# A change to a kernel

A Trainium2 kernel in raw Bass. Each change is traced through the code before it is run; then its result is given, and at the end why.

## The inputs

From the reference program:

~~~python
D_MODEL = 1024
BATCH = 1
SEQ = 256
DEPTH = 1
N_META = 16
CONV_W = D_MODEL // 2
CONV_GROUPS = 8
LRU_W = D_MODEL // 2
LRU_HEADS = 8
D_MIX = CONV_W + LRU_W
D_IN = 2 * CONV_W + 2 * LRU_W
CONV_K = 31
LRU_CONV_K = 4
RG_C = 8.0
N_EXPERTS = 32
TOP_K = 4
D_EXPERT = D_MODEL
SWIGLU_ALPHA = 1.702
SWIGLU_LIMIT = 7.0
NORM_EPS = 1e-6
LN_EPS = 1e-5
kernel_name = "hymba_conformer_rglru_moe_block"
_drawn_inputs = setup_inputs
def setup_inputs(seed: int = 0) -> dict:
    key = jax.random.key(seed)
    ks = jax.random.split(key, 24)
    f32 = jnp.float32
    L = DEPTH
    nrm = lambda k, shape, fan_in: jax.random.normal(k, shape, f32) * (fan_in ** -0.5)
    small = lambda k, shape, s=0.02: jax.random.normal(k, shape, f32) * s
    blk = LRU_W // LRU_HEADS
    u = jax.random.uniform(ks[14], (L, LRU_W), f32, 0.9, 0.999)
    a0 = u ** (1.0 / RG_C)
    lam = jnp.log(a0) - jnp.log1p(-a0)
    return {
        "x": jax.random.normal(ks[0], (BATCH, SEQ, D_MODEL), f32),
        "meta_tokens": jax.random.normal(ks[1], (N_META, D_MODEL), f32),
        "g_mix": 1.0 + small(ks[2], (L, D_MODEL)),
        "w_in": nrm(ks[3], (L, D_MODEL, D_IN), D_MODEL),
        "conv_dw_w": nrm(ks[4], (L, CONV_K, CONV_W), CONV_K),
        "conv_dw_b": small(ks[5], (L, CONV_W)),
        "conv_ln_g": 1.0 + small(ks[6], (L, CONV_W)),
        "conv_ln_b": small(ks[7], (L, CONV_W)),
        "lru_conv_w": nrm(ks[8], (L, LRU_CONV_K, LRU_W), LRU_CONV_K),
        "lru_conv_b": small(ks[9], (L, LRU_W)),
        "lru_wa": nrm(ks[10], (L, LRU_HEADS, blk, blk), blk),
        "lru_ba": small(ks[11], (L, LRU_W)),
        "lru_wx": nrm(ks[12], (L, LRU_HEADS, blk, blk), blk),
        "lru_bx": small(ks[13], (L, LRU_W)),
        "lru_lambda": lam,
        "w_out": nrm(ks[15], (L, D_MIX, D_MODEL), D_MIX),
        "g_ffn": 1.0 + small(ks[16], (L, D_MODEL)),
        "w_router": nrm(ks[17], (L, D_MODEL, N_EXPERTS), D_MODEL),
        "b_router": small(ks[18], (L, N_EXPERTS), 0.01),
        "w_gate_up": nrm(ks[19], (L, N_EXPERTS, D_MODEL, 2 * D_EXPERT), D_MODEL),
        "b_gate_up": small(ks[20], (L, N_EXPERTS, 2 * D_EXPERT)),
        "w_down": nrm(ks[21], (L, N_EXPERTS, D_EXPERT, D_MODEL), D_EXPERT),
        "b_down": small(ks[22], (L, N_EXPERTS, D_MODEL)),
        "g_final": 1.0 + small(ks[23], (D_MODEL,)),
    }
def setup_inputs(seed=0):
    import zlib
    import numpy as np
    out = dict(_drawn_inputs(seed))
    spreads = {}
    factors = {'lru_ba': 14.985, 'lru_bx': 10.75, 'b_gate_up': 5.563, 'b_down': 6.398, 'g_final': 8.45}
    for name, (base, spread) in spreads.items():
        noise = np.random.default_rng([zlib.crc32(name.encode()), seed]).standard_normal(out[name].shape)
        drawn = base * np.exp(spread * noise) if base else spread * noise
        out[name] = __import__('jax').numpy.asarray(drawn.astype(out[name].dtype))
    for name, factor in factors.items():
        out[name] = (out[name] * factor).astype(out[name].dtype)
    return out
~~~

## The kernel

This version passes the check below. Parts that the changes do not touch are left out, as marked.

~~~python
import concourse.bass as bass
from concourse import mybir
from concourse.alu_op_type import AluOpType as ALU
from contextlib import ExitStack
import numpy as np
f32 = mybir.dt.float32
bf16 = mybir.dt.bfloat16
i32 = mybir.dt.int32
ACT = mybir.ActivationFunctionType
AX = mybir.AxisListType
P = 128
D = 1024
KD = D // P
META = 16
SEQ = 256
T = META + SEQ
TT = SEQ // P
CW = 512
CC = CW // P
TAPS = 31
POOL_TAPS = (9, 10, 10, 11)
PROD = 4
LTAPS = 4
NE = 32
TOPK = 4
F2 = 2 * D
SLOTS = 64
EXTRA = SEQ // SLOTS - 1
CAND = EXTRA * NE
XCOLS = 16
ITEMS = NE + XCOLS
TURN = 10
LIST = 7
FINE = 6
NEG_EPS, LN_EPS = 1e-6, 1e-5
V_CW, V_CB, V_LG, V_LB, V_LW, V_LCB, V_BA, V_BX = 0, 31, 32, 33, 34, 38, 39, 40
NV = 41
NG = 2 * KD
GP = 4
PK = KD // GP
C_ID, C_TRI, C_SLOT = 0, P, 2 * P
C_TRI96 = 3 * P
C_RR = C_TRI96 + CAND
C_THRB = C_RR + P
C_SEL = C_THRB + P
C_IOTA = C_SEL + NE + 1
C_EID = C_IOTA + XCOLS
C_THRC = C_EID + 1
C_COLS = C_THRC + 1
# ... lines 50 to 64 left out
    return c
def build(nc, x, meta, g_mix, w_in, cdw, cdb, clg, clb, lcw, lcb, lwa, lba, lwx, lbx, lam,
          w_out, g_ffn, w_router, b_router, w_gu, b_gu, w_dn, b_dn, g_final, const, out):
    ctx = ExitStack()
    with ctx:
        def sb(name, cols, dt=f32):
            return ctx.enter_context(nc.sbuf_tensor(name, [P, cols], dt))
        def sem(name):
            return ctx.enter_context(nc.semaphore(name))
        gu_ring = ctx.enter_context(nc.sbuf_tensor("gu_ring", [P, 2, KD, F2], f32))
        dn_odd = ctx.enter_context(nc.sbuf_tensor("dn_odd", [P, KD // 2, D], f32))
        dn_ring = ctx.enter_context(nc.sbuf_tensor("dn_ring", [P, KD, D], f32))
        xh = ctx.enter_context(nc.sbuf_tensor("xh", [P, TT, D], f32))
        reg2 = sb("reg2", KD * T)
        reg3 = sb("reg3", KD * T)
        reg4 = sb("reg4", CC * 302 + T + CC * SEQ + SEQ)
        bgu = sb("bgu", 512)
        tails = sb("tails", 512)
        cst = sb("cst", C_COLS)
        ones = sb("ones", P)
        ones_b, tri_b = sb("ones_b", P, bf16), sb("tri_b", P, bf16)
        colv = sb("colv", CC * NV + NG)
        wr = ctx.enter_context(nc.sbuf_tensor("wr", [P, KD, NE], f32))
        tiny = sb("tiny", 112)
        gffn = sb("gffn", KD)
        ident = cst[:, C_ID:C_ID + P]
        tri = cst[:, C_TRI:C_TRI + P]
        slot_no = cst[:, C_SLOT:C_SLOT + P]
        uT = reg2[:, :].rearrange("p (k t) -> p k t", k=KD)
        xT = reg3[:, :].rearrange("p (k t) -> p k t", k=KD)
        scr = gu_ring[:, 0, 0:4, :].rearrange("p a b -> p (a b)")
        o = 2 * F2
        rx = scr[:, o:o + CC * 275].rearrange("p (c t) -> p c t", c=CC)
        o += CC * 275
        lru = []
        for _ in range(5):
            lru.append(scr[:, o:o + CC * T].rearrange("p (c t) -> p c t", c=CC))
            o += CC * T
            if len(lru) == 2:
                o = 0
        rg, lu, ltau, li, lr = lru
        metah = gu_ring[0:META, 1, KD - 1, 0:D]
        vrow = gu_ring[0:NV, 1, KD - 2, 0:CW]
        grow = gu_ring[0:NG, 1, KD - 2, CW:CW + P]
        o = 0
        gpad = reg4[:, o:o + CC * 302].rearrange("p (c t) -> p c t", c=CC)
        o += CC * 302
        sig = reg4[:, o:o + T]
        o += T
        yc = reg4[:, o:o + CC * SEQ].rearrange("p (c t) -> p c t", c=CC)
        o += CC * SEQ
        lnr = reg4[:, o:o + SEQ]
        lnsq = gpad[:, :, 0:SEQ]
        bdiag = xh[:, 0, :].rearrange("p (c n) -> p c n", c=2 * CC)
        dg = yc[:, 0, :].rearrange("p (t n) -> p t n", t=TT)
        prod = xh[:, 1, :].rearrange("p (i t) -> p i t", i=PROD)
        lamc = tiny[:, 32:36]
        dgm = yc[0:META, 1, 0:META]
        hsq = reg4[:, 0:4 * SEQ].rearrange("p (d t) -> p d t", d=4)
        xn = xh
        hT = reg2[:, 0:KD * SEQ].rearrange("p (d t) -> p d t", d=KD)
        o = 0
        xgT = reg3[:, 0:512].rearrange("p (k s) -> p k s", k=KD)
        xgn = reg3[:, 512:1024]
        xglu = reg3[:, 1024:1536]
        sigm = reg3[:, 1536:2048]
        lin = reg4[:, 0:512]
        actv = lin
        actT = reg4[:, 512:1024]
        yv = reg4[:, 1024:1536]
        gT = reg4[:, 1536:1792]
        onehot = reg4[:, 1792:1920].rearrange("p (t s) -> p t s", t=TT)
        wonehot = reg4[:, 1920:2176].rearrange("p (t s) -> p t s", t=TT)
        tabs = reg4[:, 2176:]
        o = 0
        def small(n):
            nonlocal o
            o += n
            return tabs[:, o - n:o]
        post = small(TT * ITEMS).rearrange("p (t e) -> p t e", t=TT)
        gatet = small(TT * ITEMS).rearrange("p (t e) -> p t e", t=TT)
        selt = small(ITEMS)
        selb = small(SLOTS)
        qi = small(XCOLS + 1).bitcast(i32)
        rt = reg4[:, 0:1024]
        o = 0
        def rsmall(n):
            nonlocal o
            o += n
            return rt[:, o - n:o]
        def two(a, n):
            return a.rearrange("p (t e) -> p t e", t=TT)
        lg = two(rsmall(TT * NE), NE)
        mx = two(rsmall(TT * 8), 8)
        gt = two(rsmall(TT * NE), NE)
        eq = two(rsmall(TT * NE), NE)
        ceq = two(rsmall(TT * NE), NE)
        ex = two(rsmall(TT * NE), NE)
        cnt = two(rsmall(TT), 1)
        den = two(rsmall(TT), 1)
        mask = two(rsmall(TT * NE // 2).bitcast(bf16), NE)
        brow = tiny[:, 48:48 + NE]
        lgT = reg4[:, 1024:1024 + SEQ]
        fx = tiny[:, 36:38]
        sel96 = tiny[0:CAND, 80:80 + XCOLS]
        sel32 = tiny[0:NE, 96:96 + XCOLS]
        top32 = slice(3 * NE, P)
        sel32b = tiny[top32, 96:96 + XCOLS]
        postT = tails[0:NE, 0:SEQ]
        gateT = wr[:, :, :].rearrange("p k e -> p (k e)")
        eps_col, ln_eps = tiny[:, 46:47], tiny[:, 47:48]
        one_col, minus_one = tiny[:, 39:40], tiny[:, 7:8]
        ssq = tiny[:, 0:3]
        rstd = tiny[:, 3:6]
        sp2 = tiny[:, 8:12]
        hba, hbx = tiny[:, 40:44], tiny[:, 24:28]
        spt = [tiny[:, 12 + 4 * i:16 + 4 * i] for i in range(4)]
        std2, rstd2 = tiny[:, 28:30], tiny[:, 30:32]
        ssq3, rstd3 = tiny[:, 40:44], tiny[:, 44:46]
        gfin = reg2[:, 0:D]
        outb = gu_ring[:, 1, 2, :].rearrange("p (t d) -> p t d", t=TT)
        sqb = gu_ring[:, 1, 3, :].rearrange("p (t d) -> p t d", t=TT)
        bank = [ctx.enter_context(nc.psum_tensor(f"bank{i}", [P, 512], f32)) for i in range(8)]
# ... lines 188 to 191 left out
        def tap_sum(c, i):
            return bank[4 + c][:, SEQ * i:SEQ * (i + 1)]
        def hacc(d):
            return bank[d % 4][:, SEQ * (d // 4):SEQ * (d // 4 + 1)]
        def col(v, c):
            return colv[:, c * NV + v:c * NV + v + 1]
        def gcol(k):
            return colv[:, CC * NV + k:CC * NV + k + 1]
# ... lines 200 to 226 left out
        lns_ok, yn_ok = sem("lns_ok"), sem("yn_ok")
        mixc_ok, mixl_ok, h_ps, h_ok = sem("mixc_ok"), sem("mixl_ok"), sem("h_ps"), sem("h_ok")
        hsq_ok, lgp_ps, lgT_ok, lgn_ps = sem("hsq_ok"), sem("lgp_ps"), sem("lgT_ok"), sem("lgn_ps")
        rt2_ok, rinv2_ok, back_ps, xn_ok = sem("rt2_ok"), sem("rinv2_ok"), sem("back_ps"), sem("xn_ok")
# ... lines 231 to 245 left out
        def gu_slot(s, j):
            return gu_ring[:, s, PK * j:PK * (j + 1), :].rearrange("p k n -> p (k n)")
        def gu_rows(e, j):
            return gu_v[e, :, PK * F2 * j:PK * F2 * (j + 1)]
        def gu_half(s, j):
            return gu_ring[:, s, 4 * j:4 * j + 4, :].rearrange("p k n -> p (k n)")
        def gu_half_rows(e, j):
            return gu_v[e, :, 4 * F2 * j:4 * F2 * (j + 1)]
        def dn_head(e):
            return dn_v[e, 0]
        def head_slot(odd):
            return (dn_odd[:, :, :] if odd else dn_ring[:, 0:4, :]).rearrange("p k n -> p (k n)")
        def quarter_slot(j):
            return dn_ring[:, 4 + 2 * j:6 + 2 * j, :].rearrange("p k n -> p (k n)")
        def quarter_rows(e, j):
            return dn_v[e, 1, :, 2 * D * j:2 * D * (j + 1)]
        def half_slot():
            return dn_ring[:, 4:8, :].rearrange("p k n -> p (k n)")
# ... lines 264 to 267 left out
        def _(sp):
            sp.dma_start(cst[:, C_ID:C_ID + P], const[:, C_ID:C_ID + P]).then_inc(id_in, 16)
            for t in range(TT):
                sp.dma_start(xh[:, t, :], x[0, t * P:(t + 1) * P, :]).then_inc(x_in[t], 16)
            for p in range(KD):
                piece = gu_ring[:, 0, p, :].rearrange("p (k b n) -> p k b n", k=KD, b=2)
# ... lines 274 to 292 left out
                    sp.dma_start(bgu[r, :], b_gu[0, :, 1024 * h + 512 * b:1024 * h + 512 * b + 512]).then_inc(bgu_in, 16)
            for b in range(2):
                sp.dma_start(tails[64 + 32 * b:96 + 32 * b, :], b_dn[0, :, 512 * b:512 * b + 512]).then_inc(tail_in, 16)
            def gu_quarters(s, e, free):
                for j in range(GP):
                    sp.wait_ge(gu_used[s], free[j])
                    sp.dma_start(gu_slot(s, j), gu_rows(e, j)).then_inc(gu_in[s][j], 16)
            def gu_single_rows(e):
                for j in range(GP):
                    k = PK * j
                    sp.wait_ge(row_used, j + 1)
                    sp.dma_start(gu_ring[:, 1, k, :], gu_v[e, :, F2 * k:F2 * (k + 1)]).then_inc(row_in[j], 16)
                    sp.wait_ge(gu_used[1], j + 1)
                    sp.dma_start(gu_ring[:, 1, k + 1, :], gu_v[e, :, F2 * (k + 1):F2 * (k + 2)]).then_inc(gu_in[1][j], 16)
            def gu_part(s, e, done, j):
                sp.wait_ge(gu_used[s], done * 2 + (j + 5))
                sp.dma_start(gu_half(s, j), gu_half_rows(e, j)).then_inc(guh_in[s][j], 16)
            def gu_load(s, e, done):
                for j in range(2):
                    gu_part(s, e, done, j)
            def head(e, odd, earlier):
                sp.wait_ge(dn_used, earlier * 2 + 1)
                sp.dma_start(head_slot(odd), dn_head(e)).then_inc(head_in[odd], 16)
            def tail_quarters(e, done):
                sp.wait_ge(dn_used, done * 2 + 2)
                sp.dma_start(quarter_slot(0), quarter_rows(e, 0)).then_inc(tail_q[0], 16)
                sp.wait_ge(y_ps, done + 1)
                sp.dma_start(quarter_slot(1), quarter_rows(e, 1)).then_inc(tail_q[1], 16)
            def tail(e, done):
                sp.wait_ge(y_ps, done + 1)
                sp.dma_start(half_slot(), dn_v[e, 1]).then_inc(half_in, 16)
            for j in range(GP):
                if j == GP - 1:
                    sp.wait_ge(xT_ps, KD)
                    sp.wait_ge(vecT, 1)
                sp.dma_start(gu_slot(1, j), gu_rows(0, j)).then_inc(gu_in[1][j], 16)
            sp.dma_start(head_slot(1), dn_head(1)).then_inc(head_in[1], 16)
            def second_load(j):
                sp.dma_start(gu_slot(0, j), gu_rows(1, j)).then_inc(gu_in[0][j], 16)
            def first_tail(j):
                if j == 0:
                    sp.wait_ge(wout_used, 3)
                else:
                    sp.wait_ge(h_ps, KD)
                sp.dma_start(quarter_slot(j), quarter_rows(0, j)).then_inc(tail_q[j], 16)
            sp.wait_ge(z_ps, CC + 2)
            second_load(2)
            sp.wait_ge(z_ps, KD)
            second_load(3)
            sp.wait_ge(wout_used, 2)
            sp.dma_start(head_slot(0), dn_head(0)).then_inc(head_in[0], 16)
            sp.wait_ge(mixl_ok, CC)
            second_load(0)
            first_tail(0)
            first_tail(1)
            second_load(1)
            sp.wait_ge(back_ps, 4)
            sp.dma_start(gfin, g_final.partition_broadcast(P)).then_inc(gfin_in, 16)
            gu_single_rows(2)
            tail_quarters(1, 0)
            head(2, 0, 0)
            gu_quarters(0, 3, (1, 2, 3, 4))
            tail_quarters(2, 1)
            head(3, 1, 1)
            gu_quarters(1, 4, (5, 6, 7, 8))
            tail_quarters(3, 2)
            head(4, 0, 2)
            gu_quarters(0, 5, (5, 6, 7, 8))
            tail_quarters(4, 3)
            head(5, 1, 3)
            gu_load(1, 6, 2)
            tail_quarters(5, 4)
            head(6, 0, 4)
            gu_load(0, 7, 2)
            tail(6, 5)
            with sp.Fori(4, TURN) as g:
                head(g * 2 - 1, 1, g * 2 - 3)
                gu_load(1, g * 2, g - 1)
                tail(g * 2 - 1, g * 2 - 2)
                head(g * 2, 0, g * 2 - 2)
                gu_load(0, g * 2 + 1, g - 1)
                tail(g * 2, g * 2 - 1)
            head(TURN * 2 - 1, 1, TURN * 2 - 3)
            gu_load(1, TURN * 2, TURN - 1)
            tail(TURN * 2 - 1, TURN * 2 - 2)
            head(TURN * 2, 0, TURN * 2 - 2)
            gu_part(0, TURN * 2 + 1, TURN - 1, 0)
            tail(TURN * 2, TURN * 2 - 1)
            gu_part(0, TURN * 2 + 1, TURN - 1, 1)
            head(TURN * 2 + 1, 1, TURN * 2 - 1)
            tail(TURN * 2 + 1, TURN * 2)
            with sp.Fori(TURN + 1, NE // 2 - 1) as g:
                gu_load(1, g * 2, g - 1)
                head(g * 2, 0, g * 2 - 2)
                tail(g * 2, g * 2 - 1)
                gu_load(0, g * 2 + 1, g - 1)
                head(g * 2 + 1, 1, g * 2 - 1)
                tail(g * 2 + 1, g * 2)
            gu_quarters(1, NE - 2, (NE + 1, NE + 1, NE + 2, NE + 2))
            gu_quarters(0, NE - 1, (NE + 1, NE + 1, NE + 2, NE + 2))
            head(NE - 2, 0, NE - 4)
            tail_quarters(NE - 2, NE - 3)
            head(NE - 1, 1, NE - 3)
            sp.wait_ge(dn_used, (NE - 2) * 2 + 2)
            sp.dma_start(quarter_slot(0), quarter_rows(NE - 1, 0)).then_inc(tail_q[0], 16)
            sp.wait_ge(y_ps, NE - 1)
            for j in range(2):
                sp.dma_start(dn_ring[:, 6 + j, :], dn_v[NE - 1, 1, :, D * (2 + j):D * (3 + j)]).then_inc(last_in[j], 16)
            sp.wait_ge(q_ok, 1)
# ... lines 402 to 408 left out
            for t, b in ((0, 1), (0, 0), (1, 0)):
                h = slice(512 * b, 512 * b + 512)
                if t == b:
                    sp.wait_ge(out_act, 1)
                else:
                    sp.wait_ge(out_ok, t + 1)
                sp.dma_start(out[0, t * P:(t + 1) * P, h], outb[:, t, h]).then_inc(out_done, 16)
            sp.wait_ge(out_done, 32 * TT)
        @block.gpsimd
        def _(pool):
# ... lines 419 to 422 left out
            for c in range(CC):
                pool.wait_ge(tap_act, 3 * c - 1 if c else 1)
                for i in range(POOL_TAPS[c]):
                    pool.wait_ge(prod_act, n + 1)
                    if i:
                        pool.wait_ge(sum_pool, n)
                    nc.gpsimd.tensor_tensor(yc[:, c, :], yc[:, c, :], prod[:, n % PROD, :], ALU.add).then_inc(sum_pool, 1)
                    n += 1
            pool.wait_ge(route_in, 48)
# ... lines 432 to 439 left out
        def _(act):
# ... lines 441 to 444 left out
            act.wait_ge(set_ok, 1)
            nc.scalar.activation(tiny[:, 38:39], one_col, ACT.Sqrt)
            act.wait_ge(meta_in, 16)
            nc.scalar.activation(reg3[0:META, 0:D], metah, ACT.Square, accum_out=ssq[0:META, 2:3]).then_inc(sq0_ok, 1)
            act.wait_ge(x_in[1], 16)
            nc.scalar.activation(reg2[:, D:2 * D], xh[:, 1, :], ACT.Square, accum_out=ssq[:, 1:2]).then_inc(sq0_ok, 1)
            act.wait_ge(ms_ok, 1)
            nc.scalar.activation(rstd, rstd, ACT.Sqrt).then_inc(rt_ok, 1)
# ... lines 453 to 457 left out
            def gate_sigmoid(c):
                act.wait_ge(zg_ps, c + 1)
                if c:
                    act.wait_ge(z_dve, c)
                nc.scalar.activation(sig, bank[2 * (c % 2) + 1][:, 0:T], ACT.Sigmoid).then_inc(zg_act, 1)
            def first_tap(c, k, out):
                src = gpad[:, c, META + k:META + k + SEQ]
                if k:
                    nc.scalar.activation(out, src, ACT.Copy, scale=col(V_CW + k, c)).then_inc(tap_act, 1)
                else:
                    nc.scalar.activation(out, src, ACT.Identity, scale=col(V_CW, c), bias=col(V_CB, c)).then_inc(tap_act, 1)
            gate_sigmoid(0)
            n = 0
            for c in range(CC):
                act.wait_ge(z_dve, c + 1)
                act.wait_ge(vec_ok, 1)
                first_tap(c, 2, yc[:, c, :])
                for i in range(POOL_TAPS[c]):
                    k = 3 + i
                    if n >= PROD:
                        act.wait_ge(sum_pool, n - PROD + 1)
                    nc.scalar.activation(prod[:, n % PROD, :], gpad[:, c, META + k:META + k + SEQ], ACT.Copy, scale=col(V_CW + k, c)).then_inc(prod_act, 1)
                    n += 1
                    if i == 1 and c:
                        first_tap(c, 0, tap_sum(c, 0))
                        first_tap(c, 1, tap_sum(c, 1))
                    if i == 5 and c < CC - 1:
                        gate_sigmoid(c + 1)
            def lru_gelu(c):
                act.wait_ge(zg_ps, CC + c + 1)
                nc.scalar.activation(rg[:, c, META:], bank[2 * (c % 2) + 1][:, META:T], ACT.Gelu_apprx_tanh).then_inc(zr_act, 1)
            def lru_rx(c):
                b = 2 * (c % 2)
                act.wait_ge(z_ps, CC + c + 1)
                if c == 0:
                    act.wait_ge(rx_zero, 1)
                nc.scalar.activation(rx[:, c, 3:3 + T], bank[b][:, 0:T], ACT.Copy).then_inc(zx_act, 1)
                act.wait_ge(zx_act, c + 1)
                nc.scalar.activation(lu[:, c, :], rx[:, c, 0:T], ACT.Identity, scale=col(V_LW, c), bias=col(V_LCB, c)).then_inc(tap_act, 1)
            def lru_copies(c):
                lru_gelu(c)
                lru_rx(c)
            lru_copies(0)
            lru_copies(1)
            lru_gelu(2)
            for c in range(CC):
                act.wait_ge(xc_ok, c + 1)
                nc.scalar.activation(lnsq[:, c, :], yc[:, c, :], ACT.Square).then_inc(sq2_ok, 1)
            nc.scalar.activation(tiny[:, 38:39], one_col, ACT.Sqrt)
            lru_rx(2)
            act.wait_ge(var_ps, 1)
            nc.scalar.activation(lnr, bank[5][:, 0:SEQ], ACT.Sqrt, scale=1.0 / CW, bias=ln_eps).then_inc(lns_ok, 1)
            def lru_gate(c):
                act.wait_ge(lg_ps, c + 1)
                nc.scalar.activation(ltau[:, c, :], bank[6 - 2 * (c % 2)][:, 0:T], ACT.Tanh, scale=0.5, bias=hba[:, c:c + 1]).then_inc(lg_act, 1)
                nc.scalar.activation(li[:, c, :], bank[7 - 2 * (c % 2)][:, 0:T], ACT.Tanh, scale=0.5, bias=hbx[:, c:c + 1]).then_inc(lg_act, 1)
                act.wait_ge(lg_act, 3 * c + 1)
                nc.scalar.activation(ltau[:, c, :], ltau[:, c, :], ACT.Tanh, scale=sp2[:, c:c + 1], bias=sp2[:, c:c + 1]).then_inc(lg_act, 1)
                act.wait_ge(lg_act, 3 * c + 3)
                nc.scalar.activation(lr[:, c, :], ltau[:, c, :], ACT.Identity, bias=one_col).then_inc(lr_act, 1)
            act.wait_ge(sp_dve, 2)
            act.wait_ge(vec_ok, 2)
            lru_gate(0)
            for c in range(CC):
                act.wait_ge(yn_ok, c + 1)
                nc.scalar.activation(yc[:, c, :], yc[:, c, :], ACT.Silu, bias=col(V_LB, c), scale=col(V_LG, c)).then_inc(mixc_ok, 1)
            lru_gelu(3)
            lru_rx(3)
            for c in range(1, CC):
                lru_gate(c)
            act.wait_ge(lr_act, CC)
            for c in range(0, CC, 2):
                nc.scalar.activation(ltau[:, c:c + 2, :], ltau[:, c:c + 2, :], ACT.Sqrt).then_inc(sq_ok, 1)
            for c in range(CC):
                act.wait_ge(rinv_ok, c + 1)
                nc.scalar.activation(rx[:, c, 0:T], lr[:, c, :], ACT.Identity, scale=2.0, bias=minus_one).then_inc(la_act, 1)
            for d in range(KD):
                act.wait_ge(h_ok, d + 1)
                if d >= 4:
                    act.wait_ge(lgp_ps, (d - 4) // 2 + 1)
                nc.scalar.activation(hsq[:, d % 4, :], hT[:, d, :], ACT.Square).then_inc(hsq_ok, 1)
            act.wait_ge(lgn_ps, 1)
            nc.scalar.activation(std2, lgn[:, :, NE], ACT.Sqrt, scale=1.0 / D, bias=eps_col).then_inc(rt2_ok, 1)
            act.wait_ge(rinv2_ok, 1)
            for i, (b, t) in enumerate(((0, 0), (0, 1), (1, 0), (1, 1))):
                act.wait_ge(back_ps, i + 1)
                nc.scalar.activation(xn[:, t, :].rearrange("q (h c p) -> q h c p", h=2, c=4)[:, :, :, 64 * b:64 * b + 64],
                                     accb[t][b][:, :].rearrange("q (p c h) -> q h c p", c=4, h=2), ACT.Copy,
                                     scale=rstd2[:, t:t + 1]).then_inc(xn_ok, 1)
            act.wait_ge(gath_half, 1)
            nc.scalar.activation(xgn[:, 0:256], tb[:, 0:256], ACT.Copy).then_inc(xgc_half, 1)
            act.wait_ge(gath_ps, 1)
            nc.scalar.activation(xgn[:, 256:512], db[:, 0:256], ACT.Copy).then_inc(xgc_ok, 1)
            act.wait_ge(ex_in, 1)
            for t in range(TT):
                nc.scalar.activation(ex[:, t, :], ex[:, t, :], ACT.Exp, scale=rstd2[:, t:t + 1]).then_inc(ex_ok, 1)
            def gather_copy(n):
                act.wait_ge(gath_ps, n + 1)
                nc.scalar.activation(xgn, tb[:, :], ACT.Copy).then_inc(xgc_ok, 1)
            def expert(n):
                act.wait_ge(glu_ok, n + 1)
                nc.scalar.activation(sigm, xglu, ACT.Sigmoid, scale=1.702).then_inc(sg_ok, 1)
                gather_copy(n + 1)
                act.wait_ge(gT_ps, n + 1)
                nc.scalar.activation(gT, gub[1][:, 0:SEQ], ACT.Copy).then_inc(gT_ok, 1)
                act.wait_ge(aT_ps, n + 1)
                nc.scalar.activation(actT, gub[0][:, :], ACT.Copy).then_inc(aT_ok, 1)
                act.wait_ge(y_ps, n + 1)
                nc.scalar.activation(yv, db[:, :], ACT.Copy).then_inc(y_ok, 1)
            expert(0)
            with act.Fori(1, NE - 2) as n:
                expert(n)
            def sigmoid(n):
                act.wait_ge(glu_ok, n + 1)
                nc.scalar.activation(sigm, xglu, ACT.Sigmoid, scale=1.702).then_inc(sg_ok, 1)
            def gates_copy(n):
                act.wait_ge(gT_ps, n + 1)
                nc.scalar.activation(gT, gub[1][:, 0:SEQ], ACT.Copy).then_inc(gT_ok, 1)
            def act_copy(n):
                act.wait_ge(aT_ps, n + 1)
                nc.scalar.activation(actT, gub[0][:, :], ACT.Copy).then_inc(aT_ok, 1)
# ... lines 579 to 589 left out
            with act.If(n_x > 0):
                gather_copy(NE)
                with act.Fori(0, n_x) as q:
                    expert(q + NE)
            nc.scalar.activation(tiny[:, 38:39], tiny[:, 39:40], ACT.Sqrt)
            def square(t, b):
                nc.scalar.activation(sqb[:, t, 512 * b:512 * b + 512], accb[t][b][:, :], ACT.Square,
                                     accum_out=ssq3[:, 2 * t + b:2 * t + b + 1]).then_inc(fin_sq, 1)
            def root(t):
                act.wait_ge(ms3_ok, t + 1)
                nc.scalar.activation(rstd3[:, t:t + 1], rstd3[:, t:t + 1], ACT.Sqrt, scale=1.0 / D, bias=eps_col).then_inc(rt3_ok, 1)
            def scaled(t, b):
                act.wait_ge(inv3_ok, t + 1)
                act.wait_ge(fin_ev, 4)
                h = slice(512 * b, 512 * b + 512)
                nc.scalar.activation(outb[:, t, h], outb[:, t, h], ACT.Copy, scale=rstd3[:, t:t + 1]).then_inc(out_act, 1)
# ... lines 606 to 620 left out
        def _(v):
            step = [0]
            def link(ins):
                step[0] += 1
                ins.then_inc(dv, 1)
                v.wait_ge(dv, step[0])
            def mark(ins):
                step[0] += 1
                ins.then_inc(dv, 1)
                return step[0]
            V = nc.vector
            V.memset(tiny[:, 36:40], 1.0)
            V.memset(minus_one, -1.0)
            V.memset(eps_col, NEG_EPS)
# ... lines 635 to 641 left out
            v.wait_ge(x_in[0], 16)
            V.tensor_tensor_reduce(out=reg2[:, 0:D], in0=xh[:, 0, :], in1=xh[:, 0, :], scale=1.0, scalar=0.0,
                                   op0=ALU.mult, op1=ALU.add, accum_out=ssq[:, 0:1]).then_inc(sq0_ok, 1)
            v.wait_ge(sq0_ok, 3)
            V.tensor_scalar(rstd, ssq, 1.0 / D, NEG_EPS, ALU.mult, ALU.add).then_inc(ms_ok, 1)
            v.wait_ge(rt_ok, 1)
            link(V.reciprocal(rstd, rstd))
            V.tensor_scalar(dgm, ident[0:META, 0:META], rstd[0:META, 2:3], None, ALU.mult)
            V.tensor_scalar(dg[:, 0, :], ident, rstd[:, 0:1], None, ALU.mult)
            V.tensor_scalar(dg[:, 1, :], ident, rstd[:, 1:2], None, ALU.mult).then_inc(dg_ok, 1)
# ... lines 652 to 656 left out
            for k in range(KD):
                if k % 2:
                    v.wait_ge(xT_act, k // 2 + 1)
                else:
                    v.wait_ge(xT_dve, k // 2 + 1)
                V.scalar_tensor_tensor(uT[:, k, :], xT[:, k, :], gcol(k), bank[3][:, 0:T], ALU.mult, ALU.mult).then_inc(uT_ok, 1)
# ... lines 663 to 683 left out
            def glu(c):
                v.wait_ge(zg_act, c + 1)
                v.wait_ge(z_ps, c + 1)
                V.tensor_tensor(gpad[:, c, TAPS - 1:TAPS - 1 + T], bank[2 * (c % 2)][:, 0:T], sig, ALU.mult).then_inc(z_dve, 1)
            last = [0, 0]
            def taps(c, first, count):
                for k in range(first, first + count):
                    v.wait_ge(dv, last[k % 2])
                    a = tap_sum(c, k % 2)
                    last[k % 2] = mark(V.scalar_tensor_tensor(a, gpad[:, c, META + k:META + k + SEQ], col(V_CW + k, c), a, ALU.mult, ALU.add))
            def merge(c):
                v.wait_ge(dv, step[0])
                v.wait_ge(sum_pool, sum(POOL_TAPS[:c + 1]))
                link(V.tensor_tensor(yc[:, c, :], tap_sum(c, 0), yc[:, c, :], ALU.add))
                V.tensor_tensor(yc[:, c, :], tap_sum(c, 1), yc[:, c, :], ALU.add).then_inc(yc_ok, 1)
            glu(0)
            v.wait_ge(z_dve, 1)
            last = [mark(V.tensor_scalar(tap_sum(0, 0), gpad[:, 0, META:META + SEQ], col(V_CW, 0), col(V_CB, 0), ALU.mult, ALU.add)),
                    mark(V.tensor_scalar(tap_sum(0, 1), gpad[:, 0, META + 1:META + 1 + SEQ], col(V_CW + 1, 0), None, ALU.mult))]
            own = [3 + POOL_TAPS[c] for c in range(CC)]
            for c in range(CC):
                if c:
                    v.wait_ge(z_dve, c + 1)
                    v.wait_ge(tap_act, 3 * c + 1)
                    last[:] = [step[0], step[0]]
                taps(c, own[c], 4)
                if c:
                    merge(c - 1)
                ahead = (10, 9, 4, 0)[c]
                taps(c, own[c] + 4, ahead)
                if c < CC - 1:
                    glu(c + 1)
                taps(c, own[c] + 4 + ahead, TAPS - own[c] - 4 - ahead)
                if c == CC - 1:
                    v.wait_ge(z_ps, CC)
                    V.memset(rx[:, :, 0:3], 0.0).then_inc(rx_zero, 1)
            merge(CC - 1)
            def lru_conv(c):
                v.wait_ge(tap_act, 11 + c)
                for k in range(1, LTAPS):
                    ins = V.scalar_tensor_tensor(lu[:, c, :], rx[:, c, k:k + T], col(V_LW + k, c), lu[:, c, :], ALU.mult, ALU.add)
                    if k < LTAPS - 1:
                        link(ins)
                    else:
                        ins.then_inc(lu_ok, 1)
            def lru_in(c):
                v.wait_ge(lr_act, c + 1)
                V.reciprocal(lr[:, c, :], lr[:, c, :]).then_inc(rinv_ok, 1)
                v.wait_ge(lu_ok, c + 1)
                link(V.scalar_tensor_tensor(li[:, c, :], li[:, c, :], 1.0, lu[:, c, :], ALU.add, ALU.mult))
            def lru_out(c):
                v.wait_ge(sq_ok, c // 2 + 1)
                v.wait_ge(rinv_ok, c + 1)
                link(V.tensor_tensor(ltau[:, c, :], ltau[:, c, :], lr[:, c, :], ALU.mult))
                link(V.memset(ltau[:, c, 0:1], 0.5))
                link(V.tensor_tensor(li[:, c, :], li[:, c, :], ltau[:, c, :], ALU.mult))
                v.wait_ge(la_act, c + 1)
                link(V.tensor_tensor_scan(lu[:, c, :], rx[:, c, 0:T], li[:, c, :], 0.0, ALU.mult, ALU.add))
                v.wait_ge(zr_act, c + 1)
                V.tensor_tensor(rg[:, c, META:], lu[:, c, META:], rg[:, c, META:], ALU.mult).then_inc(mixl_ok, 1)
            def normal(c):
                v.wait_ge(xc_ok, c + 1)
                V.tensor_tensor(yc[:, c, :], yc[:, c, :], lnr, ALU.mult).then_inc(yn_ok, 1)
            lru_conv(0)
            lru_conv(1)
            v.wait_ge(mean_ps, 1)
            for c in range(CC):
                V.scalar_tensor_tensor(yc[:, c, :], bank[4][:, 0:SEQ], -1.0 / CW, yc[:, c, :], ALU.mult, ALU.add).then_inc(xc_ok, 1)
            lru_conv(2)
            v.wait_ge(lns_ok, 1)
            link(V.reciprocal(lnr, lnr))
            for c in range(CC):
                normal(c)
            lru_in(0)
            lru_conv(3)
            lru_in(1)
            lru_in(2)
            lru_out(0)
            lru_out(1)
            lru_in(3)
            lru_out(2)
            lru_out(3)
            def one_hot(n):
                for t in range(TT):
                    ins = V.tensor_scalar(onehot[:, t, :], slot_no[:, 0:SLOTS], post[:, t, bass.ds(n, 1)], None, ALU.is_equal)
                ins.then_inc(oh_ok, 1)
            for d in range(KD):
                v.wait_ge(h_ps, d + 1)
                V.tensor_tensor(hT[:, d, :], hacc(d), xT[:, d, META:], ALU.add).then_inc(h_ok, 1)
            for b in range(4):
                ins = V.tensor_copy(selt[b * NE:(b + 1) * NE, 0:NE], ident[b * NE:(b + 1) * NE, b * NE:(b + 1) * NE])
            link(ins)
            def select(n):
                V.tensor_scalar(selb, ones[:, 0:SLOTS], selt[:, bass.ds(n, 1)], None, ALU.mult).then_inc(selb_ok, 1)
            select(0)
            v.wait_ge(lgp_ps, 4)
            V.tensor_copy(lgT, bank[4][:, 0:SEQ]).then_inc(lgT_ok, 1)
            v.wait_ge(route_in, 48)
            v.wait_ge(rt2_ok, 1)
            for t in range(TT):
                link(V.scalar_tensor_tensor(lg[:, t, :], brow, std2[:, t:t + 1], lgn[:, t, 0:NE], ALU.mult, ALU.add))
            for t in range(TT):
                link(V.max(mx[:, t, :], lg[:, t, :]))
            V.reciprocal(rstd2, std2).then_inc(rinv2_ok, 1)
            v4 = mx[:, :, TOPK - 1:TOPK].to_broadcast([P, TT, NE])
            link(V.tensor_tensor(gt[:, :, :], lg[:, :, :], v4, ALU.is_gt))
            link(V.tensor_tensor(eq[:, :, :], lg[:, :, :], v4, ALU.is_equal))
            link(V.tensor_reduce(cnt[:, :, 0], gt[:, :, :], axis=AX.X, op=ALU.add))
            for t in range(TT):
                link(V.tensor_tensor_scan(ceq[:, t, :], ones[:, 0:NE], eq[:, t, :], cnt[:, t, :], ALU.mult, ALU.add))
            link(V.scalar_tensor_tensor(eq[:, :, :], ceq[:, :, :], float(TOPK), eq[:, :, :], ALU.is_le, ALU.mult))
            V.tensor_tensor(mask[:, :, :], gt[:, :, :], eq[:, :, :], ALU.add).then_inc(mask_ok, 1)
            V.tensor_tensor(ex[:, :, :], lg[:, :, :], mx[:, :, 0:1].to_broadcast([P, TT, NE]), ALU.subtract).then_inc(ex_in, 1)
# ... lines 797 to 802 left out
            def gathered(n):
                v.wait_ge(xgT_ps, n + 1)
                V.tensor_tensor(xgT[:, :, :], tb[:, :].rearrange("p (k s) -> p k s", k=KD),
                                gffn[:, :].unsqueeze(2).to_broadcast([P, KD, SLOTS]), ALU.mult).then_inc(xg_ok, 1)
            def first_gathered(k, src):
                return V.tensor_tensor(xgT[:, k:k + 4, :], src.rearrange("p (k s) -> p k s", k=4),
                                       gffn[:, k:k + 4].unsqueeze(2).to_broadcast([P, 4, SLOTS]), ALU.mult)
# ... lines 810 to 818 left out
            def over_64():
                v.wait_ge(x_pe, 1)
                V.tensor_scalar(fx[c9, 0:1], db[c9, 0:1], cst[c9, C_THRC:C_THRC + 1], None, ALU.is_gt).then_inc(x_dve, 1)
            def list_places():
                v.wait_ge(x_pe, 2)
                V.tensor_copy(fx[c9, 1:2], db[c9, 1:2]).then_inc(fx_ok, 1)
                v.wait_ge(fx_ok, 1)
                V.tensor_scalar(sel96, cst[c9, C_IOTA:C_IOTA + XCOLS], fx[c9, 1:2], fx[c9, 0:1], ALU.is_equal, ALU.mult).then_inc(x_dve, 1)
# ... lines 827 to 836 left out
                def half(a, b):
                    return a.rearrange("p (k q) -> p k q", k=4)[:, :, 64 * b:64 * b + 64]
# ... lines 839 to 855 left out
            def freed_after(g):
                return g * 2 + 6
            def two_experts(g, **first):
                expert(g * 2, 1, freed_after(g), **first)
                expert(g * 2 + 1, 0, freed_after(g))
# ... lines 861 to 893 left out
            def gained(t, b):
                h = slice(512 * b, 512 * b + 512)
                V.tensor_tensor(outb[:, t, h], accb[t][b][:, :], gfin[:, h], ALU.mult).then_inc(fin_ev, 1)
            def sum_sq(t):
                v.wait_ge(fin_sq, 2 * t + 2)
                V.tensor_tensor(rstd3[:, t:t + 1], ssq3[:, 2 * t:2 * t + 1], ssq3[:, 2 * t + 1:2 * t + 2], ALU.add).then_inc(ms3_ok, 1)
            def inverse(t):
                v.wait_ge(rt3_ok, t + 1)
                V.reciprocal(rstd3[:, t:t + 1], rstd3[:, t:t + 1]).then_inc(inv3_ok, 1)
            def scaled(t, b):
                h = slice(512 * b, 512 * b + 512)
                v.wait_ge(inv3_ok, t + 1)
                v.wait_ge(fin_ev, 4)
                V.tensor_scalar(outb[:, t, h], outb[:, t, h], rstd3[:, t:t + 1], None, ALU.mult).then_inc(out_ok, 1)
# ... lines 908 to 922 left out
        def _(pe):
            mm = nc.tensor.matmul
            def keep_busy(b, n):
                for _ in range(n):
                    mm(b[:, 0:P], ones[:, :], ones[:, :], start=True, stop=True)
            pe.wait_ge(set_ok, 1)
            keep_busy(bank[6], 9)
            pe.wait_ge(id_in, 16)
            pe.wait_ge(g_in, 32)
            nc.tensor.transpose(bank[7][:, 512 - NG:512], grow, ident[0:NG, 0:NG]).then_inc(g_ps, 1)
            pe.wait_ge(meta_in, 16)
            for k in range(KD):
                if k == KD - 1:
                    pe.wait_ge(g_ok, 1)
                nc.tensor.transpose(bank[k][:, 0:META], metah[:, k * P:(k + 1) * P], ident[0:META, 0:META])
            for t in range(TT):
                pe.wait_ge(x_in[t], 16)
                for k in range(KD):
                    ins = nc.tensor.transpose(bank[k][:, META + t * P:META + (t + 1) * P], xh[:, t, k * P:(k + 1) * P], ident)
                    if t == TT - 1:
                        ins.then_inc(xT_ps, 1)
            pe.wait_ge(dg_ok, 1)
            pe.wait_ge(xT_act, 2)
            mm(bank[3][:, 0:META], ones[0:META, :], dgm, start=True, stop=True)
            for t in range(TT):
                ins = mm(bank[3][:, META + t * P:META + (t + 1) * P], ones[:, :], dg[:, t, :], start=False, stop=True, skip_group_check=True)
            ins.then_inc(rb_ps, 1)
            def z_half(p, b):
                pe.wait_ge(win_in[p][b], 16)
                first = b
                if 2 <= p < CC + 2:
                    if b:
                        pe.wait_ge(zg_act, p - 1)
                    else:
                        pe.wait_ge(z_dve, p - 1)
                if p >= CC + 2:
                    if b:
                        pe.wait_ge(zr_act, p - CC - 1)
                    else:
                        pe.wait_ge(zx_act, p - CC - 1)
                w = gu_ring[:, 0, p, :].rearrange("p (k b n) -> p k b n", k=KD, b=2)
                t0 = META if b and p >= CC else 0
                for k in range(KD):
                    if p == 0 and first:
                        pe.wait_ge(uT_ok, k + 1)
                    ins = mm(bank[2 * (p % 2) + b][:, t0:T], w[:, k, b, :], uT[:, k, t0:], start=(k == 0), stop=(k == KD - 1))
                if first:
                    ins.then_inc(zg_ps, 1)
                else:
                    ins.then_inc(z_ps, 1)
            def lru_gates(c):
                pe.wait_ge(lu_ok, c + 1)
                if c == 1:
                    pe.wait_ge(lns_ok, 1)
                if c > 1:
                    pe.wait_ge(lg_act, 3 * c - 4)
                mm(bank[6 - 2 * (c % 2)][:, 0:T], bdiag[:, c, :], lu[:, c, :], start=True, stop=True)
                mm(bank[7 - 2 * (c % 2)][:, 0:T], bdiag[:, CC + c, :], lu[:, c, :], start=True, stop=True).then_inc(lg_ps, 1)
            def mean(c, after):
                pe.wait_ge(yc_ok, after)
                return mm(bank[4][:, 0:SEQ], ones[:, :], yc[:, c, :], start=(c == 0), stop=(c == CC - 1))
            def out_proj(k, d):
                m = rg[:, k - CC, META:] if k >= CC else yc[:, k, :]
                return mm(hacc(d), dn_ring[:, k, d * P:(d + 1) * P], m, start=(k == 0 and d < 4), stop=(k == KD - 1), skip_group_check=True)
            for p in range(KD):
                z_half(p, 1)
                if p == 0:
                    pe.wait_ge(vec_in, 16 * 8)
                    for c in range(CC):
                        ins = nc.tensor.transpose(bank[7][:, c * NV:(c + 1) * NV], vrow[:, c * P:(c + 1) * P], ident[0:NV, 0:NV])
                    ins.then_inc(vecT, 1)
                if p == CC + 2:
                    for c in range(3):
                        mean(c, c + 1)
                    mean(3, 4).then_inc(mean_ps, 1)
                if p == KD - 1:
                    lru_gates(1)
                z_half(p, 0)
                if p == CC + 2:
                    for c in range(CC):
                        pe.wait_ge(sq2_ok, c + 1)
                        ins = mm(bank[5][:, 0:SEQ], ones[:, :], lnsq[:, c, :], start=(c == 0), stop=(c == CC - 1))
                    ins.then_inc(var_ps, 1)
                    pe.wait_ge(lruw_in, 64)
                    lru_gates(0)
            lru_gates(2)
            pe.wait_ge(zx_act, CC)
            pe.wait_ge(zr_act, CC)
            keep_busy(bank[0], 6)
            for k in range(KD - 1):
                if k < CC:
                    pe.wait_ge(mixc_ok, k + 1)
                else:
                    pe.wait_ge(mixl_ok, k - CC + 1)
                if k % 2 == 0:
                    pe.wait_ge(wout_in[k // 2], 16)
                for d in range(KD):
                    ins = out_proj(k, d)
                if k % 2:
                    ins.then_inc(wout_used, 1)
                if k == 0:
                    lru_gates(3)
            def logits(i):
                pe.wait_ge(h_ok, 2 * i + 2)
                for j in range(2):
                    mm(bank[4][64 * j:64 * j + NE, 0:SEQ], wr[:, 2 * i + j, :], hT[:, 2 * i + j, :], start=(i == 0), stop=(i == 3))
                pe.wait_ge(hsq_ok, 2 * i + 2)
                for j in range(2):
                    ins = mm(bank[4][64 * j + NE:64 * j + 2 * NE, 0:SEQ], ones[:, 0:NE], hsq[:, (2 * i + j) % 4, :], start=(i == 0), stop=(i == 3))
                ins.then_inc(lgp_ps, 1)
            def turned_back(t, b, chunks=range(4)):
                for j in chunks:
                    d = 4 * b + j
                    ins = mm(accb[t][b][:, j * P:(j + 1) * P], hT[:, d, t * P:(t + 1) * P], ident, start=(j == 0), stop=True, skip_group_check=True)
                if j == 3:
                    ins.then_inc(back_ps, 1)
            pe.wait_ge(mixl_ok, CC)
            pe.wait_ge(wr_ok, 1)
            for d in range(KD):
                if d >= 4:
                    pe.wait_ge(h_ok, d - 3)
                ins = out_proj(KD - 1, d)
                ins.then_inc(h_ps, 1)
                if d in (3, 5):
                    logits(d // 2 - 1)
            logits(2)
            logits(3)
            turned_back(0, 0, (0, 1))
            pe.wait_ge(cst_in, 16)
            pe.wait_ge(lgT_ok, 1)
            for t in range(TT):
                ins = mm(lgn[:, t, :], lgT[:, t * P:(t + 1) * P], cst[:, C_SEL:C_SEL + NE + 1], start=(t == 0), stop=True, skip_group_check=True)
            ins.then_inc(lgn_ps, 1)
            turned_back(0, 0, (2, 3))
            turned_back(1, 0)
            turned_back(0, 1)
            turned_back(1, 1)
            pe.wait_ge(mask_ok, 1)
            pe.wait_ge(tri_ok, 2)
            mm(bank[6][:, 0:NE], tri_b[:, :], mask[:, 0, :], start=True, stop=True)
            mm(bank[6][:, NE:2 * NE], ones_b[:, :], mask[:, 0, :], start=False, stop=False, skip_group_check=True)
            mm(bank[6][:, NE:2 * NE], tri_b[:, :], mask[:, 1, :], start=False, stop=True, skip_group_check=True).then_inc(pos_ps, 1)
            def bias(n):
                pe.wait_ge(selb_ok, n + 1)
                for b in range(2):
                    for h in range(2):
                        r = slice(32 * (2 * b + h), 32 * (2 * b + h) + NE)
                        mm(gub[b][64 * h:64 * h + 64, :], selb[r, :], bgu[r, :], start=True, stop=False)
            def gather(n, after):
                pe.wait_ge(oh_ok, after)
                for t in range(TT):
                    for h in range(2):
                        ins = mm(tb[64 * h:64 * h + 64, :], onehot[:, t, :], xn[:, t, 512 * h:512 * h + 512],
                                 start=(t == 0), stop=(t == TT - 1))
                ins.then_inc(gath_ps, 1)
            def turn_gathered(n):
                pe.wait_ge(xgc_ok, n + 1)
                for c in range(4):
                    ins = nc.tensor.transpose(tb[:, c * P:(c + 1) * P], xgn[:, c * P:(c + 1) * P], ident)
                ins.then_inc(xgT_ps, 1)
            def first_gather(out, at):
                for t in range(TT):
                    for h in range(2):
                        ins = mm(out[64 * h:64 * h + 64, 0:256], onehot[:, t, :], xn[:, t, 512 * h + at:512 * h + at + 256],
                                 start=(t == 0), stop=(t == TT - 1))
                return ins
            def first_turn(out, at):
                for c in (0, 1):
                    ins = nc.tensor.transpose(out[:, c * P:(c + 1) * P], xgn[:, at + c * P:at + (c + 1) * P], ident)
                return ins
            def second_turn():
                pe.wait_ge(xgc_ok, 1)
                first_turn(db[:, 256:512], 256).then_inc(xgT_ps, 1)
            def counts():
                for b in range(EXTRA):
                    for t in range(TT):
                        ins = mm(db[b * NE:(b + 1) * NE, 0:1], mask[:, t, :], ones_b[:, 0:1], start=(t == 0), stop=(t == TT - 1))
                ins.then_inc(x_pe, 1)
# ... lines 1101 to 1109 left out
            def combine(n, last=False):
                pe.wait_ge(y_ok, n + 1)
                for t in range(TT):
                    for h in range(2):
                        ins = mm(accb[t][h][:, :], gT[64 * h:64 * h + 64, t * P:(t + 1) * P], yv[64 * h:64 * h + 64, :],
                                 start=False, stop=True, skip_group_check=True)
                        if last:
                            ins.then_inc(bd_ps, 1)
            def gate_up(n, s, loads, before, hooks=(), halves=False, freed=4, rows_out=False, rows_in=False):
# ... lines 1119 to 1124 left out
                for j in range(KD):
# ... lines 1126 to 1131 left out
                    if rows_in and j % PK == 0:
                        pe.wait_ge(row_in[j // PK], 16)
                    if not halves and j % PK == (PK - 1 if rows_in else 0):
                        pe.wait_ge(gu_in[s][j // PK], loads * 16)
                    for b in range(2):
# ... lines 1137 to 1146 left out
            def gates_turned(n):
                pe.wait_ge(gu_read, n + 1)
                for t in range(TT):
                    ins = nc.tensor.transpose(gub[1][:, t * P:(t + 1) * P], wonehot[:, t, :], ident)
                ins.then_inc(gT_ps, 1)
            def act_turned(n):
                pe.wait_ge(act_ok, n + 1)
                for c in range(4):
                    ins = nc.tensor.transpose(gub[0][:, c * P:(c + 1) * P], actv[:, c * P:(c + 1) * P], ident)
                ins.then_inc(aT_ps, 1)
            def down(n, odd, heads, tails, quarters=False, last=False):
                pe.wait_ge(aT_ok, n + 1)
                for k in range(KD):
# ... lines 1160 to 1165 left out
                    if not quarters and k == 4:
                        pe.wait_ge(half_in, tails * 16)
                    w = dn_odd if odd and k < 4 else dn_ring
                    at = (k % 4) * P + (k // 4) * SLOTS
                    for h in range(2):
# ... lines 1171 to 1187 left out
            def expert(n, s, loads, before, heads, tails, quarters=False, **extra):
                expert_up(n, s, loads, before, **extra)
                down(n, 1 - s, heads, tails, quarters)
            def list_places():
                pe.wait_ge(x_dve, 1)
                pe.wait_ge(y_ok, LIST * 2)
                mm(db[c9, 1:2], cst[c9, C_TRI96:C_TRI96 + CAND], fx[c9, 0:1], start=True, stop=True).then_inc(x_pe, 1)
            def wait_places():
                pe.wait_ge(x_dve, 2)
            def wait_list():
                pe.wait_ge(x_dve, 3)
            def add_b_down():
                pe.wait_ge(tail_in, 32)
                for t in range(TT):
                    for b in range(2):
                        r = slice(64 + 32 * b, 96 + 32 * b)
                        mm(accb[t][b][:, :], gateT[r, t * P:(t + 1) * P], tails[r, :],
                           start=False, stop=True, skip_group_check=True)
# ... lines 1206 to 1227 left out
            def two_experts(g, first=None, behind=None, then=None):
                expert(g * 2, 1, g - 2, g * 2 - 1, g + 1, g * 2 - 5, halves=True, **(first or {}))
                if behind:
                    behind()
                expert(g * 2 + 1, 0, g - 2, g * 2, g + 1, g * 2 - 4, halves=True, **(then or {}))
# ... lines 1233 to 1264 left out
def kernel(**inputs):
# ... lines 1266 to 1274 left out
    for name in names + ["shape_constants"]:
        a = constants() if name == "shape_constants" else _np.ascontiguousarray(inputs[name])
        arrays[f"in_{name}"] = a
        args.append(nc.dram_tensor(f"in_{name}", a.shape, _mybir.dt.from_np(a.dtype), kind="ExternalInput").ap())
    out = nc.dram_tensor("out_0", (1, SEQ, D), _mybir.dt.float32, kind="ExternalOutput").ap()
# ... lines 1280 to 1283 left out
~~~

## The check

Each version is built for the chip and then run in the instruction-level simulator with its race detector on. The run must end, and the outputs must be finite and agree with the reference within bounds. A version can fail by a data race, a semaphore race, a deadlock, NaN or inf, wrong values, a read of memory that it has not written, or a refusal by the build. The simulator fills memory that was never written with NaN and refuses most reads of bytes that still belong to an earlier tile.

## Change 1, to the kernel above

~~~diff
--- before.py
+++ after.py
@@ -343,9 +343,9 @@
             sp.dma_start(head_slot(0), dn_head(0)).then_inc(head_in[0], 16)
             sp.wait_ge(mixl_ok, CC)
             second_load(0)
+            second_load(1)
             first_tail(0)
             first_tail(1)
-            second_load(1)
             sp.wait_ge(back_ps, 4)
             sp.dma_start(gfin, g_final.partition_broadcast(P)).then_inc(gfin_in, 16)
             gu_single_rows(2)
@@ -517,6 +517,7 @@
                 nc.scalar.activation(lr[:, c, :], ltau[:, c, :], ACT.Identity, bias=one_col).then_inc(lr_act, 1)
             act.wait_ge(sp_dve, 2)
             act.wait_ge(vec_ok, 2)
+            nc.scalar.activation(tiny[:, 38:39], one_col, ACT.Silu)
             lru_gate(0)
             for c in range(CC):
                 act.wait_ge(yn_ok, c + 1)
@@ -1008,7 +1009,6 @@
             lru_gates(2)
             pe.wait_ge(zx_act, CC)
             pe.wait_ge(zr_act, CC)
-            keep_busy(bank[0], 6)
             for k in range(KD - 1):
                 if k < CC:
                     pe.wait_ge(mixc_ok, k + 1)
~~~

### Trace

1. The hunks in order.
 - Sync queue: `second_load(1)` moves from after `first_tail(1)` to directly after `second_load(0)`. It touches `gu_ring[:, 0, 2:4, :]` and `gu_in[0][1]`.
 - Scalar queue: an added `activation(tiny[:, 38:39], one_col, ACT.Silu)` before `lru_gate(0)`. It touches `tiny` columns 38 and 39, and no semaphore.
 - Tensor queue: `keep_busy(bank[0], 6)` is removed. It touches `bank[0]` columns 0 to 127, with no increment and no wait inside.

2. Which bytes does `second_load(1)` write? `gu_slot(0, 1)` is `gu_ring[:, 0, PK*1:PK*2, :]`. With KD = 8 and GP = 4, PK is 2, so these are rows 2 and 3 of slot 0. F2 is 2048, so in the flat view `scr` (rows 0 to 3, 8192 columns) they are columns 4096 to 8191.

3. What lives there? `o = 2 * F2` = 4096. `rx` has CC * 275 = 1100 columns: 4096 to 5195. The list then takes CC * T = 4 * 272 = 1088 columns each. Its first entry is at 5196 to 6283 and its second at 6284 to 7371. At length two, `o = 0`, so the other three lie at 0 to 3263. By `rg, lu, ltau, li, lr = lru`, `rg` and `lu` are in rows 2 and 3, while `ltau`, `li` and `lr` are in rows 0 and 1. So `second_load(1)` overwrites `rx`, `rg` and `lu`.

4. Who still reads those bytes late? On the Vector queue `lru_out(c)` reads `rx`, `lu` and `rg`, and ends with `V.tensor_tensor(rg[:, c, META:], ...).then_inc(mixl_ok, 1)`. The sync queue's `sp.wait_ge(mixl_ok, CC)` covers the four of them. The Tensor queue reads `rg` too: `out_proj` takes `m = rg[:, k - CC, META:] if k >= CC`. That covers k = 4 to 7.

5. Does any wait before the moved load cover those matmuls? The sync queue has passed `z_ps` CC + 2 and KD, `wout_used` 2 and `mixl_ok` 4. `wout_used` rises when k is odd in `range(KD - 1)`: at k = 1, 3 and 5. Value 2 means k = 3 has finished, and every k up to 3 reads `yc`, not `rg`. Nothing here covers k = 4, 5, 6 or 7.

6. Trips of the projection: k = 4 waits `mixl_ok` 1, k = 5 waits 2, k = 6 waits 3. The last, k = 7, stands after `pe.wait_ge(mixl_ok, CC)` and `pe.wait_ge(wr_ok, 1)` and reads `rg[:, 3, META:]` for d = 0 to 7, each with `ins.then_inc(h_ps, 1)`; from d = 4 it also waits `h_ok`. So the reads of `rg[:, 3]` cannot begin until `mixl_ok` is 4, the same event that releases the load.

7. What ordered this in the old version? `first_tail(1)` has `sp.wait_ge(h_ps, KD)`, met only after all eight k = 7 matmuls, and `second_load(1)` followed it. `first_tail(0)` waited `wout_used` 3, ending k = 5. The move puts the load ahead of both waits. `second_load` itself holds no wait.

8. Could the DMA queue hold the load back? `second_load(0)` ahead of it writes rows 0 and 1 and is not waited on. The Trainium skill's page "DMA: Bandwidth & Descriptors" says that any semaphore wait is done on the issuing sequencer before dispatch and that only the completion semaphore orders dependent work. Neither load waits for the Tensor engine, so nothing protects `rg`. The write by DMA and the matmul reads of `rg[:, 3]` are unordered on every schedule; k = 6 may be caught as well.

9. `second_load(0)` itself: rows 0 and 1 hold `ltau`, `li` and `lr`. `lru_gates` reads `lu`, not these, and all Vector uses precede `mixl_ok` 4. Its place is unchanged, so it closes. `first_tail(0)` and `first_tail(1)` keep their own waits on `dn_ring` rows; being issued later does them no harm.

10. The added Silu: column 39 is set by `V.memset(tiny[:, 36:40], 1.0)`, and the queue passed `set_ok` early. Column 38 is already the scratch of the two Sqrt preloads on this queue; `fx` is 36:38, so no printed reader is there. A table switch before the Tanh costs only time.

11. The removed `keep_busy`: are its results read? `out_proj(0, 0)` has `start=True` on `bank[0]`, clearing the bank's written bits, and `d = 4` then overwrites the upper half. `zx_act` and `zr_act` waits remain above it. No order is lost.

12. Omitted lines (`expert_up`, `gate_up`, `down`) cannot add a wait to the printed sync sequence between `mixl_ok` and the load. The one fault is the load of `gu_ring` slot 0 rows 2 and 3 against matmul reads of `rg`. The race detector should report it before wrong values can be compared.

Verdict before the run: it fails with a data race (chance of passing: 3 in 100).

### Result

The version failed with a data race.

~~~text
RaceCondition: Single-core race (core 0)
WRITE(gu_ring) without proper synchronization with prior op READ(gu_ring) which is PE instruction #225, but this WRITE is only synchronized with PE instructions through #217. The current op is SDMA packets on HWDGE queue of SP (qSPDynamicHW) engines 0,1,2,3,4,5,6,7,8,9,10,11,12,13,14,15 (#54 on engine 0).
Prior Instruction I-2241 :  PE Matmult out=[dt.float32@bank3_set+256:[[512, 128], [1, 256]]] in=[dt.float32@gu_ring_set+5212:[[32768, 128], [1, 256]], dt.float32@dn_ring_set+4992:[[8192, 128], [1, 128]]] start_tensor_calc=False stop_tensor_calc=False tile_size=(128, 128) tile_position=(0, 0) 
Current Instruction I-113 :  SP DMACopy out=[dt.float32@gu_ring_set+4096:[[32768, 128], [1, 4096]]] in=[dt.float32@in_w_gate_up_set+2101248:[[16384, 128], [1, 4096]]] queue=qSPDynamicHW mode=Copy oob_is_err=True cce_op=AluOpType.bypass single_packet=False ant_dge_precooked=True  update:S[gu_in0_1]+=16
~~~

## Trying a fix

Step 5 found this fault. The WRITE is `second_load(1)`, at `gu_ring` 4096. PE #225, reading 5212 = 5196 + 16 and `dn_ring` 4992, is k = 4, d = 7; #217, eight matmuls earlier, ends k = 3, as `wout_used` 2 guarantees. A wait on `h_ps` KD covers k = 4 to 7.

~~~diff
--- before.py
+++ after.py
@@ -344,4 +344,5 @@
             sp.wait_ge(mixl_ok, CC)
             second_load(0)
+            sp.wait_ge(h_ps, KD)
             second_load(1)
             first_tail(0)
~~~

`h_ps` reaches KD only when all k = 7 matmuls have finished, after every `rg` read on the Tensor queue, and `mixl_ok` CC already covers the Vector uses. The load stays ahead of both tails. The new wait also holds back `first_tail(0)`, but no printed step up to `h_ps` KD needs that tail, so a deadlock is unlikely. The added Silu and the removed `keep_busy` look harmless; left-out lines are the remaining risk. Chance of passing: 95 in 100.

The patched version passed the check.

The run confirms that `h_ps` at KD closes the reported race with no new fault; the patched version was not run on a chip. The patch cures it but adds more order than needed: `first_tail(0)`, which needed only `wout_used` 3, now also waits for `h_ps` KD. `second_load(1)` is released by the same count as before the change, so it gains only its place ahead of the tails. Issuing `first_tail(0)` before the new wait would spare that tail.

## Why change 1 failed

The Trainium skill's page "DMA: Bandwidth & Descriptors" says that the DMA engines do not wait on semaphores and that any wait is done on the issuing sequencer before dispatch. So a load that overwrites another engine's operand needs a wait on its own queue, ahead of it, that covers the operand's last reader; the message names a reader that no such wait covers. `mixl_ok` 4 says only that the Vector products are done, not that k = 4 to 7 have read them. The old order was protected by `sp.wait_ge(h_ps, KD)` inside `first_tail(1)`. In the failing version, on a chip (not run), the load could overwrite `rg` under the k = 7 matmuls.

The trace in hindsight. The trace's forecast was right. Steps 5 to 8 decided it. Step 8 centres on `rg[:, 3]` and adds "k = 6 may be caught as well", while the pair reported lay on `rg[:, 0]`, which step 5 had already left uncovered. Step 10 is loose in "the two Sqrt preloads on this queue": three are printed, two before the added Silu and one after it. Its remark that a table switch "costs only time" was not tested by the failing run. The patched version keeps the Silu and the removal of `keep_busy`, and the check accepts them together with the new wait.

To carry over. When a load into a reused buffer is moved ahead of other loads, list the waits inside the ones it now precedes, and check that those left cover the last use of the old bytes on every engine, reads as well as writes, not just on the engine that wrote them.
